# A change to a kernel

A Trainium2 kernel in Tile. Each change is traced through the code before it is run; then its result is given, and at the end why.

## The inputs

From the reference program:

~~~python
D_MODEL = 1024
BATCH = 1
SEQ = 128
DEPTH = 2
DEC_BATCH = 1
DEC_SEQ = 512
PAST_LEN = 256
GRID_W = 64
EPS = 1e-6
H_RET = 4
DK_RET = 64
DV_RET = 128
RET_W = H_RET * DV_RET
RET_CHUNK = 64
H_MLA = 8
Q_LORA = 384
KV_LORA = 256
D_NOPE = 64
D_ROPE = 32
D_VMLA = 64
MLA_W = H_MLA * D_VMLA
ROPE_BASE = 10000.0
Q_BLOCK = 128
F_GROUPS = 4
F_GROUP_W = 128
FOURIER_W = F_GROUPS * F_GROUP_W
N_BRANCH = 3
BRANCH_W = 512
SPLITS = [H_RET * DK_RET, H_RET * DK_RET, RET_W, RET_W,
          Q_LORA, KV_LORA, D_ROPE, MLA_W,
          FOURIER_W, FOURIER_W,
          N_BRANCH * D_MODEL]
IN_W = 256 + 256 + 512 + 512 + 384 + 256 + 32 + 512 + 512 + 512 + 3 * D_MODEL
kernel_name = "hybrid_diffusion_retention_mla_fourier_step"
_drawn_inputs = setup_inputs
def setup_inputs(seed: int = 0) -> dict:
    key = jax.random.key(seed)
    ks = jax.random.split(key, 20)
    f32 = jnp.float32
    nrm = lambda k, shape, s: jax.random.normal(k, shape, f32) * s
    gam = 1.0 - 2.0 ** (-5.0 - jnp.arange(H_RET, dtype=f32))
    logit = jnp.log(gam) - jnp.log1p(-gam)
    return {
        "x_prompt": nrm(ks[0], (BATCH, SEQ, D_MODEL), 1.0),
        "x_sample": nrm(ks[1], (DEC_BATCH, DEC_SEQ, D_MODEL), 1.0),
        "cache_ckv": nrm(ks[2], (DEC_BATCH, DEPTH, PAST_LEN, KV_LORA), 1.0),
        "cache_krope": nrm(ks[3], (DEC_BATCH, DEPTH, PAST_LEN, D_ROPE), 1.0),
        "state_ret": nrm(ks[4], (DEC_BATCH, DEPTH, 2, H_RET, DK_RET, DV_RET), 0.5),
        "c": nrm(ks[5], (DEC_BATCH, D_MODEL), 1.0),
        "c_ctx": nrm(ks[6], (D_MODEL,), 1.0),
        "norm_g": 1.0 + nrm(ks[7], (DEPTH, D_MODEL), 0.02),
        "w_mod": nrm(ks[8], (DEPTH, D_MODEL, 3 * D_MODEL), 0.3 * D_MODEL ** -0.5),
        "b_mod": nrm(ks[9], (DEPTH, 3 * D_MODEL), 0.01),
        "w_in": nrm(ks[10], (DEPTH, D_MODEL, IN_W), D_MODEL ** -0.5),
        "ret_decay_logit": logit[None, None, :] + nrm(ks[11], (DEPTH, 2, H_RET), 0.05),
        "q_norm_g": 1.0 + nrm(ks[12], (DEPTH, Q_LORA), 0.02),
        "w_q_up": nrm(ks[13], (DEPTH, Q_LORA, H_MLA * (D_NOPE + D_ROPE)), Q_LORA ** -0.5),
        "kv_norm_g": 1.0 + nrm(ks[14], (DEPTH, KV_LORA), 0.02),
        "w_kv_up": nrm(ks[15], (DEPTH, KV_LORA, H_MLA * (D_NOPE + D_VMLA)), KV_LORA ** -0.5),
        "w_branch": nrm(ks[16], (DEPTH, N_BRANCH, BRANCH_W, D_MODEL), BRANCH_W ** -0.5),
        "w_out": nrm(ks[17], (DEPTH, D_MODEL, D_MODEL), D_MODEL ** -0.5),
        "final_norm_g": 1.0 + nrm(ks[18], (D_MODEL,), 0.02),
    }
def setup_inputs(seed=0):
    import zlib
    import numpy as np
    out = dict(_drawn_inputs(seed))
    spreads = {}
    factors = {'cache_ckv': 8.0,
     'cache_krope': 8.0,
     'state_ret': 4.03,
     'q_norm_g': 8.0,
     'w_q_up': 5.618,
     'kv_norm_g': 2.993,
     'w_kv_up': 3.063,
     'final_norm_g': 2.898}
    for name, (base, spread) in spreads.items():
        noise = np.random.default_rng([zlib.crc32(name.encode()), seed]).standard_normal(out[name].shape)
        drawn = base * np.exp(spread * noise) if base else spread * noise
        out[name] = __import__('jax').numpy.asarray(drawn.astype(out[name].dtype))
    for name, factor in factors.items():
        out[name] = (out[name] * factor).astype(out[name].dtype)
    return out
~~~

## The kernel

This version passes the check below. Parts that the changes do not touch are left out, as marked.

~~~python
import numpy as np
from contextlib import ExitStack
import concourse.bass as bass
import concourse.tile as tile
from concourse import mybir
from concourse.masks import make_identity
F32 = mybir.dt.float32
F32R = mybir.dt.float32r
AF = mybir.ActivationFunctionType
ALU = mybir.AluOpType
AX = mybir.AxisListType
P = 128
D = 1024
NK = 8
T = 512
TP = 128
TT = 640
NT = 5
DEPTH = 2
EPS = 1e-6
PAST = 256
KEYS = PAST + TT
C_RQ, C_RK, C_RV, C_RZ, C_LAT = 0, 256, 512, 1024, 1536
C_MZ, C_FU, C_FZ, C_GL = 2208, 2720, 3232, 3744
SCALE = 96.0 ** -0.5
def build(nc, tc, A, O):
    PE, ACT, DVE, POOL = nc.tensor, nc.scalar, nc.vector, nc.gpsimd
    root = ExitStack()
    def pool(stack, name, bufs=1, **kw):
        return stack.enter_context(tc.tile_pool(name=name, bufs=bufs, reuse_waits="tile", **kw))
# ... lines 31 to 42 stand in the diff
        return sb.rearrange("p (h n) -> p h n", h=2)
    def split(hi, lo, src, scale=None, heng=None, leng=None):
        (heng or ACT)
        if scale is None:
            if heng is DVE or heng is POOL:
                heng.tensor_copy(hi, src)
            else:
                ACT.copy(hi, src)
            (leng or DVE).tensor_tensor(lo, src, hi.bitcast(F32), op=ALU.subtract)
        else:
            ACT.mul(hi, src, scale)
            DVE.scalar_tensor_tensor(lo, src, scale, hi.bitcast(F32), op0=ALU.mult, op1=ALU.subtract)
    def mm3(out, ah, al, bh, bl, first, last):
        PE.matmul(out, ah, bh, start=first, stop=False)
        PE.matmul(out, ah, bl, start=False, stop=False)
        PE.matmul(out, al, bh, start=False, stop=last)
    def wraw(view, a, n):
        raw = wp.tile([P, 1024], F32, name="raw", tag="raw", bufs=2)
        rv = raw[:, : a * n].rearrange("p (a n) -> p a n", a=a)
        nc.sync.dma_start(rv, view)
        return rv
    def wtiles(a, n):
        hi = wp.tile([P, 1024], F32R, name="wh", tag="wh", bufs=4)
        lo = wp.tile([P, 1024], F32R, name="wl", tag="wl", bufs=4)
        return (hi[:, : a * n].rearrange("p (a n) -> p a n", a=a),
                lo[:, : a * n].rearrange("p (a n) -> p a n", a=a))
    def wload(view, a, n):
        rv = wraw(view, a, n)
        hi, lo = wtiles(a, n)
        split(hi, lo, rv, leng=POOL)
        return hi, lo
    def rows(w, k0, nk, c0, n):
        return w[k0 * P:(k0 + nk) * P, c0:c0 + n].rearrange("(k p) n -> p k n", p=P)
    ident = cp.tile([P, P], F32, name="ident")
# ... lines 77 to 79 left out
    mhalf = cp.tile([P, 16], F32, name="mhalf")
# ... lines 81 to 95 left out
    lg = cp.tile([P, 16], F32, name="lg")
# ... lines 97 to 106 left out
    ACT.activation(cth, cT, AF.Tanh, scale=0.5)
    DVE.scalar_tensor_tensor(cth, cth, 1.0, cT, op0=ALU.add, op1=ALU.mult)
# ... lines 109 to 112 left out
    ACT.activation(ey, ab, AF.Exp, scale=-1.0)
    DVE.tensor_scalar(ab, ey, 2.0, None, op0=ALU.add)
    DVE.reciprocal(ab, ab)
    DVE.tensor_tensor(ey, ey, ab, op=ALU.mult)
    DVE.tensor_tensor(ab, ey, ey, op=ALU.mult)
    pl = cp.tile([P, 16], F32, name="pl")
    DVE.memset(pl, 1.0 / 19.0)
    for n in (17, 15, 13, 11, 9, 7, 5, 3, 1):
        DVE.tensor_tensor(pl, pl, ab, op=ALU.mult)
        DVE.tensor_scalar(pl, pl, 1.0 / n, None, op0=ALU.add)
# ... lines 123 to 131 stand in the diff
    ACT.activation(dec, dec, AF.Exp)
    modT = [cp.tile([P, 24, 2], F32, name=f"modT{l}") for l in range(DEPTH)]
    def mod(l, b, mp_, nk=2, bufs=2):
        ps = sm()
        for j in range(NK // nk):
            rv = mp_.tile([P, nk, 512], F32, name="mraw", tag="mraw", bufs=bufs)
            nc.sync.dma_start(rv, A["w_mod"][l].rearrange("(p k) n -> p k n", k=NK)[:, nk * j:nk * j + nk, 512 * b:512 * b + 512])
            for i in range(nk):
                k = nk * j + i
# ... lines 141 to 147 stand in the diff
            PE.matmul(po[:, 2 * j:2 * j + 2], mp[:, j * P:(j + 1) * P], sel, start=True, stop=True)
        bt = vT[:, 16 + 24 * l + 4 * b:20 + 24 * l + 4 * b]
        DVE.tensor_tensor(modT[l][:, 4 * b:4 * b + 4, :], po[:, 0:8].rearrange("p (n c) -> p n c", c=2),
                          bt.unsqueeze(2).to_broadcast([P, 4, 2]), op=ALU.add)
        if b in (2, 3):
            n0 = 4 * (b - 2)
# ... lines 154 to 156 left out
    hh = [hp.tile([P, TT], F32R, name=f"hh{k}") for k in range(NK)]
    hl = [hp.tile([P, TT], F32R, name=f"hl{k}") for k in range(NK)]
    om = [hp.tile([P, TT], F32, name=f"om{w}") for w in range(4)]
    xd = [[dp.tile([P, TT], F32, name=f"xd{l}_{d}") for d in range(NK)] for l in range(DEPTH)]
    def rms_bcast(tp, xts):
        S = tp.tile([P, TT], F32, name="nS", tag="nS", bufs=1)
# ... lines 163 to 169 left out
        ps = sm()
# ... lines 171 to 181 left out
    def make_h(l, tp, xts):
        R = rms_bcast(tp, xts)
        for d in range(NK):
            u = tp.tile([P, TT], F32, name="nu", tag="ntmp", bufs=2)
            for c, s in ((0, slice(0, T)), (1, slice(T, TT))):
                DVE.scalar_tensor_tensor(u[:, s], xts[d][:, s], modT[l][:, 8 + d, c:c + 1], R[:, s],
                                         op0=ALU.mult, op1=ALU.mult)
                bias = modT[l][:, d, c:c + 1]
# ... lines 190 to 192 left out
    PASSES = ((0, 0), (0, 1), (1, 0))
    def gemmT(ps, ws, xs, nk, first=True, last=True):
# ... lines 195 to 199 left out
    def inT(l, c0):
        w = wload(rows(A["w_in"][l], 0, NK, c0, P), NK, P)
        ps = big()
        gemmT(ps, w, (hh, hl), NK)
        return ps
    def inN(l, c0):
        ws = [wload(rows(A["w_in"][l], 4 * i, 4, c0, 256), 4, 256) for i in range(2)]
        for t in range(NT):
            ps = sm()
            ts_ = slice(t * P, (t + 1) * P)
            for k in range(NK):
# ... lines 211 to 221 stand in the diff
        for hf in range(2):
            c0 = C_LAT + 336 * hf
            pa = big()
            acc = [sm()[:, 0:336], sm()[:, 0:336], sm()[:, 0:336], pa[:, 0:336], pa[:, 512:848]]
            for k0, nk in ((0, 3), (3, 3), (6, 2)):
                wh, wl = wload(rows(A["w_in"][l], k0, nk, c0, 336), nk, 336)
# ... lines 228 to 240 left out
        DVE.tensor_scalar(ss[:, 1, :], ss[:, 1, :], 1.0 / 256, EPS, op0=ALU.mult, op1=ALU.add)
        POOL.tensor_tensor(ss, ss, mhalf[:, 0:10].rearrange("p (a b) -> p a b", a=2), op=ALU.pow)
        DVE.tensor_scalar(ss[:, 0, :], ss[:, 0, :], SCALE, None, op0=ALU.mult)
        gkv = ap.tile([P, 256], F32, name="gkv")
        nc.sync.dma_start(gkv, A["kv_norm_g"][l].partition_broadcast(P))
        ckh = ap.tile([P, 2, KEYS], F32R, name="ckh")
        ckl = ap.tile([P, 2, KEYS], F32R, name="ckl")
        kth = [ap.tile([96, KEYS], F32R, name=f"kth{i}") for i in range(3)]
# ... lines 249 to 255 stand in the diff
                nc.sync.dma_start(cn, A["cache_ckv"][0, l, kt * P:(kt + 1) * P, :])
                nc.sync.dma_start(kr[:, 64:96], A["cache_krope"][0, l, kt * P:(kt + 1) * P, :])
            else:
                t = kt - 2
                DVE.scalar_tensor_tensor(cn, lat[t][:, 384:640], ss[:, 1, t:t + 1], gkv, op0=ALU.mult, op1=ALU.mult)
                src = lat[t][:, 640:672]
# ... lines 262 to 276 left out
        for k in range(3):
            rv = wraw(A["w_q_up"][l, k * P:(k + 1) * P, :].unsqueeze(1), 1, 768)
            hi, lo = wtiles(1, 768)
# ... lines 280 to 302 left out
        wkv = []
        for k in range(2):
            rv = wraw(A["w_kv_up"][l, k * P:(k + 1) * P, :].unsqueeze(1), 1, 1024)
            hi, lo = wtiles(1, 1024)
            s = rv.rearrange("p a (h two e) -> p (a two) h e", two=2, e=64)
            hv = hi.rearrange("p a (two h e) -> p (a two) h e", two=2, e=64)
            lv = lo.rearrange("p a (two h e) -> p (a two) h e", two=2, e=64)
# ... lines 310 to 392 stand in the diff
        DVE.tensor_tensor(out, po[0:64, :n], tmp[:, :n], op=ALU.add)
    def softmax(ap, Sv, n, total):
        nm = ap.tile([P, 1], F32, name="nm", tag="nm", bufs=3)
        DVE.tensor_reduce(nm, Sv, axis=AX.XY if len(Sv.shape) == 3 else AX.X, op=ALU.max, negate=True)
        pt = ap.tile([P, 768], F32, name="pt", tag="pt", bufs=2)
        pv = h2(pt) if len(Sv.shape) == 3 else pt[:, :n]
        ACT.activation(pv, Sv, AF.Exp, bias=nm, accum_out=total)
        return pt
# ... lines 401 to 408 stand in the diff
                o = 16 * r + 8 * two
                i = 16 * r + 8 * (1 - two)
# ... lines 411 to 423 stand in the diff
        s0h = rp.tile([P, 4, P], F32R, name="s0h")
        s0l = rp.tile([P, 4, P], F32R, name="s0l")
        split(s0h, s0l, s0)
        vh = [rp.tile([P, 512], F32R, name=f"vh{t}") for t in range(NT)]
        vl = [rp.tile([P, 512], F32R, name=f"vl{t}") for t in range(NT)]
# ... lines 429 to 446 stand in the diff
            DVE.tensor_copy(kn, ps[:, :P])
            kw = rp.tile([P, 2, 2, 64], F32, name="kw", tag="kw", bufs=1)
            for e in range(2):
                for d in range(2):
                    DVE.tensor_scalar(kw[:, e, d, :], kn[:, 64 * e:64 * e + 64], dec[:, l, d, 2 * pr + e:2 * pr + e + 1],
                                      None, op0=ALU.mult)
            kwh = rp.tile([P, 2, P], F32R, name="kwh", tag="kwh", bufs=1)
            kwl = rp.tile([P, 2, P], F32R, name="kwl", tag="kwl", bufs=1)
# ... lines 455 to 538 stand in the diff
            un = [None] * 4
            for t, ps in inN(l, C_FU + 256 * ch):
                if t < 4:
                    un[t] = fp.tile([P, 256], F32, name=f"un{t}", tag=f"un{t}", bufs=2)
                    ACT.copy(un[t], ps)
                else:
# ... lines 545 to 551 stand in the diff
                    DVE.tensor_tensor(f, un[s], un[s + 2], op=op)
# ... lines 553 to 559 stand in the diff
                U = sm()
# ... lines 561 to 567 stand in the diff
                uh = fp.tile([P, 512], F32R, name="uh", tag="uh", bufs=2)
                ul = fp.tile([P, 512], F32R, name="ul", tag="ul", bufs=2)
                split(uh, ul, U, scale=1.0 / 256)
                V = big()
                Cs, Ss = (cf[0][:, 0, 0:P], cf[1][:, 0, 0:P]), (cf[0][:, 0, P:256], cf[1][:, 0, P:256])
                mm3(V[:, 0:256], Cs[0], Cs[1], uh[:, 0:256], ul[:, 0:256], True, True)
                mm3(V[:, 512:768], Ss[0], Ss[1], uh[:, 256:512], ul[:, 256:512], True, True)
# ... lines 575 to 585 left out
                Up = sm()
                mm3(Up[:, :256], uph[:, gs], upl[:, gs], tp_[0][:, 0, :], tp_[1][:, 0, :], True, True)
                split(upc[0][:, g, :], upc[1][:, g, :], Up[:, 0:P], scale=1.0 / 128)
                split(ups[0][:, g, :], ups[1][:, g, :], Up[:, P:256], scale=-1.0 / 128)
        Vp = sm()
        fl2 = lambda a: a.rearrange("p g n -> p (g n)")
        mm3(Vp, cf[0][:, 0, 0:P], cf[1][:, 0, 0:P], fl2(upc[0]), fl2(upc[1]), True, False)
# ... lines 593 to 598 stand in the diff
        for t in range(NT):
            PE.transpose(ps[:, t * P:(t + 1) * P], xn[t][:, d * P:(d + 1) * P], ident)
        xt = prep.tile([P, TT], F32, name=f"xt{d}")
        DVE.tensor_copy(xt, ps[:, :TT])
        nc.scalar.dma_start(xd[0][d], xt)
        xts.append(xt)
# ... lines 605 to 608 left out
    for l in range(DEPTH):
        with ExitStack() as s:
            attention(l, pool(s, f"at{l}"))
        s2 = ExitStack()
        rp2 = pool(s2, f"res{l}")
# ... lines 614 to 638 stand in the diff
                    if l == 1 and n == 0 and d in (2, 6):
                        mod(1, 4 + d // 4, gp)
# ... lines 641 to 647 stand in the diff
                    gemmT(ps, (wb[0][:, :, o:o + P], wb[1][:, :, o:o + P]), (brh, brl), 4)
                    if n == 0:
# ... lines 650 to 662 stand in the diff
                fj = xp.tile([P, P], F32, name="fj")
                yf = xp.tile([P, NT, D], F32, name="yf")
# ... lines 665 to 671 stand in the diff
                gemmT(ps, w, (mh, ml), NK)
                xt = (orr + off)[d]
                for c, a, b, o in ((0, 0, 320, 0), (0, 320, 512, 512), (1, 512, 640, 704)):
                    DVE.scalar_tensor_tensor(xt[:, a:b], ps[:, o:o + b - a], modT[l][:, 16 + d, c:c + 1], xo[:, a:b],
                                             op0=ALU.mult, op1=ALU.add)
                if l + 1 < DEPTH:
                    nc.scalar.dma_start(xd[l + 1][d], xt)
                else:
                    for t in range(NT):
                        pt = sm()
# ... lines 682 to 702 left out
def _constants():
    k = {}
    p = np.arange(128)
    sel = np.zeros((128, 2), np.float32)
    for j in range(4):
        for c in range(2):
            sel[32 * j + c, c] = 1.0
    k["k_sel"] = sel
# ... lines 711 to 717 stand in the diff
    cos, sin = [], []
    for pos in (i // 64, i % 64):
        ang = (pos.astype(f32)[:, None] * inv[None, :]).astype(np.float64)
        cos += [np.cos(ang), np.cos(ang)]
        sin += [-np.sin(ang), np.sin(ang)]
    k["k_rope"] = np.concatenate(cos + sin, 1).astype(f32)
    s = np.arange(256)[:, None]
    te = 2 * np.arange(128)[None, :]
# ... lines 726 to 734 left out
def _pack(inputs):
    arrays = {n: np.ascontiguousarray(a) for n, a in inputs.items()}
    rows = [arrays[n].reshape(-1, 128) for n in ("norm_g", "b_mod", "final_norm_g", "q_norm_g")]
# ... lines 738 to 740 left out
_OUTS = [("y_prompt", (1, 128, 1024)), ("y_sample", (1, 512, 1024)), ("new_ckv", (1, 2, 128, 256)),
         ("new_krope", (1, 2, 128, 32)), ("new_ret", (1, 2, 2, 4, 64, 128))]
def kernel(**inputs):
# ... lines 744 to 748 left out
    A = {n[3:]: nc.dram_tensor(n, a.shape, mybir.dt.from_np(a.dtype), kind="ExternalInput").ap()
         for n, a in arrays.items()}
    O = {n: nc.dram_tensor("out_" + n, s, F32, kind="ExternalOutput").ap() for n, s in _OUTS}
# ... lines 752 to 755 left out
~~~

## The check

Each version is built for the chip and then run in the instruction-level simulator with its race detector on. The run must end, and the outputs must be finite and agree with the reference within bounds. A version can fail by a data race, a semaphore race, a deadlock, NaN or inf, wrong values, a read of memory that it has not written, or a refusal by the build. The simulator fills memory that was never written with NaN and refuses most reads of bytes that still belong to an earlier tile. Tile gives a tile its slot at its first write; tiles of one tag take their slots in the order in which the code first writes them, while other ready work may be reordered; a deadlock over slots is found when the kernel is built.

## Change 1, to the kernel above

~~~diff
--- before.py
+++ after.py
@@ -31,12 +31,15 @@
     cp = pool(root, "cp")
     hp = pool(root, "hp")
     wp = pool(root, "wp", 4)
+    fl = pool(root, "fl", 2)
     pp = pool(root, "pp", 2, space=bass.MemoryType.PSUM)
     dp = pool(root, "dp", 1, space=bass.MemoryType.DRAM)
     def big():
         return pp.tile([P, 1024], F32, name="big", tag="big", bufs=2)
     def sm():
-        return pp.tile([P, 512], F32, name="sm", tag="sm", bufs=4)
+        return pp.tile([P, 512], F32, name="sm", tag="sm", bufs=3)
+    def fillp():
+        return pp.tile([P, 512], F32, name="fill", tag="fill", bufs=1)
     def halves(ps):
         return ps.rearrange("p (h n) -> p h n", h=2)[:, :, :320]
     def h2(sb):
@@ -123,9 +126,10 @@
     DVE.scalar_tensor_tensor(pl, pl, -2.0, ey, op0=ALU.mult, op1=ALU.mult)
     DVE.scalar_tensor_tensor(lg, lg, 0.0, pl, op0=ALU.min, op1=ALU.add)
     lgv = lg.rearrange("p (l d h) -> p l d h", l=2, d=2)
-    lgc = cp.tile([P, 2, 4], F32, name="lgc")
-    DVE.tensor_copy(lgc[0:64], lgv[0:64, :, 0, :])
-    DVE.tensor_copy(lgc[64:128], lgv[64:128, :, 1, :])
+    lgc = cp.tile([P, 2, 2, 2], F32, name="lgc")
+    lgp = lg.rearrange("p (l d h e) -> p l d h e", l=2, d=2, e=2)
+    for e in range(2):
+        DVE.tensor_copy(lgc[64 * e:64 * e + 64], lgp[64 * e:64 * e + 64, :, :, :, e])
     dec = cp.tile([P, 2, 2, 4], F32, name="dec")
     for d in range(2):
         DVE.tensor_scalar(dec[:, :, d, :], lgv[:, :, d, :], expo[:, d:d + 1], None, op0=ALU.mult)
@@ -141,7 +145,7 @@
                 g = 32 * (k % 4)
                 PE.matmul(ps[g:g + 32, :], cs[:, k, :], rv[:, i, :], start=(k < 4), stop=(k >= 4),
                           tile_position=(0, g))
-        mp = mp_.tile([P, 512], F32, name="mp", tag="mp", bufs=1)
+        mp = fl.tile([P, 512], F32, name="mp", tag="th", bufs=2)
         ACT.copy(mp, ps)
         po = sm()
         for j in range(4):
@@ -211,11 +215,16 @@
                 wh, wl = ws[k // 4]
                 mm3(ps[:, :256], hh[k][:, ts_], hl[k][:, ts_], wh[:, k % 4, :], wl[:, k % 4, :], k == 0, k == NK - 1)
             yield t, ps[:, :256]
-    def silu2(tp, l, c0):
-        z = halves(inT(l, c0))
-        th = tp.tile([P, TT], F32, name="th", tag="th", bufs=2)
-        ACT.activation(h2(th), z, AF.Tanh, scale=0.5)
-        DVE.scalar_tensor_tensor(h2(th), h2(th), 1.0, z, op0=ALU.add, op1=ALU.mult)
+    def silu2(l, c0):
+        w = wload(rows(A["w_in"][l], 0, NK, c0, P), NK, P)
+        th = fl.tile([P, TT], F32, name="th", tag="th", bufs=2)
+        for h in range(2):
+            ps = fillp()[:, :320]
+            hs = slice(320 * h, 320 * h + 320)
+            for k in range(NK):
+                mm3(ps, w[0][:, k, :], w[1][:, k, :], hh[k][:, hs], hl[k][:, hs], k == 0, k == NK - 1)
+            ACT.activation(th[:, hs], ps, AF.Tanh, scale=0.5)
+            DVE.scalar_tensor_tensor(th[:, hs], th[:, hs], 1.0, ps, op0=ALU.add, op1=ALU.mult)
         return th
     def attention(l, ap):
         lat = [ap.tile([P, 768], F32, name=f"lat{t}", tag="qn", bufs=5) for t in range(NT)]
@@ -249,7 +258,7 @@
         ktl = [ap.tile([96, KEYS], F32R, name=f"ktl{i}") for i in range(3)]
         krp = big()
         for kt in range(7):
-            cn = ap.tile([P, 256], F32, name="cn", tag="cn", bufs=2)
+            cn = ap.tile([P, 256], F32, name="cn", tag="ft", bufs=2)
             kr = ap.tile([P, 96], F32, name="kr", tag="kr", bufs=2)
             POOL.memset(kr[:, 0:64], 0.0)
             if kt < 2:
@@ -310,83 +319,117 @@
             split(hv, lv, s)
             wkv.append((hi[:, 0, :], lo[:, 0, :]))
         rsum = ap.tile([P, NT, 8], F32, name="rsum")
-        vt = [None] * 7
-        for hd in range(8):
-            if hd % 4 == 0:
-                for kt in range(7):
-                    ps = sm()
-                    for k in range(2):
-                        cs_ = slice(512 + 64 * hd, 512 + 64 * hd + 256)
-                        mm3(ps[:, :256], ckh[:, k, kt * P:(kt + 1) * P], ckl[:, k, kt * P:(kt + 1) * P],
-                            wkv[k][0][:, cs_], wkv[k][1][:, cs_], k == 0, k == 1)
-                    vt[kt] = ap.tile([P, 4, P], F32R, name=f"vt{kt}", tag=f"vt{kt}", bufs=1)
-                    split(vt[kt][:, :, 0:64], vt[kt][:, :, 64:128], ps[:, :256].rearrange("p (h e) -> p h e", h=4))
-            if hd % 2 == 0:
-                ps = big()
+        vt = [[None] * 7 for _ in range(2)]
+        qT = [None] * 8
+        pts = {}
+        def values(g):
+            for kt in range(7):
+                ps = sm()
                 for k in range(2):
-                    for i, (a, b) in enumerate(PASSES):
-                        for h in range(2):
-                            PE.matmul(ps[:, 512 * h:512 * h + 448], wkv[k][a][:, 64 * hd:64 * hd + 128],
-                                      (ckh, ckl)[b][:, k, 448 * h:448 * h + 448],
-                                      start=(k == 0 and i == 0), stop=(k == 1 and i == 2))
-                pv = ps.rearrange("p (h n) -> p h n", h=2)[:, :, :448]
-                for e in range(2):
-                    s = (hd + e) % 3
-                    split(h2(kth[s][0:64, :]), h2(ktl[s][0:64, :]), pv[64 * e:64 * e + 64])
-            kh, kl = kth[hd % 3], ktl[hd % 3]
+                    cs_ = slice(512 + 256 * g, 768 + 256 * g)
+                    mm3(ps[:, :256], ckh[:, k, kt * P:(kt + 1) * P], ckl[:, k, kt * P:(kt + 1) * P],
+                        wkv[k][0][:, cs_], wkv[k][1][:, cs_], k == 0, k == 1)
+                v = ap.tile([P, 4, P], F32R, name=f"vt{kt}", tag=f"vt{kt}", bufs=1)
+                split(v[:, :, 0:64], v[:, :, 64:128], ps[:, :256].rearrange("p (h e) -> p h e", h=4))
+                vt[g][kt] = v
+        def keys(hd):
+            ps = big()
+            for k in range(2):
+                for i, (a, b) in enumerate(PASSES):
+                    for h in range(2):
+                        PE.matmul(ps[:, 512 * h:512 * h + 448], wkv[k][a][:, 64 * hd:64 * hd + 128],
+                                  (ckh, ckl)[b][:, k, 448 * h:448 * h + 448],
+                                  start=(k == 0 and i == 0), stop=(k == 1 and i == 2))
+            pv = ps.rearrange("p (h n) -> p h n", h=2)[:, :, :448]
+            for e in range(2):
+                s = (hd + e) % 3
+                split(h2(kth[s][0:64, :]), h2(ktl[s][0:64, :]), pv[64 * e:64 * e + 64])
+        def queries(hd):
             ps = big()
             for t in range(NT):
                 PE.transpose(ps[0:96, t * P:(t + 1) * P], qn[t][:, 96 * hd:96 * hd + 96], ident)
             qh = ap.tile([96, TT], F32R, name="qh", tag="qh", bufs=2)
             ql = ap.tile([96, TT], F32R, name="ql", tag="ql", bufs=2)
             split(qh, ql, ps[0:96, :TT])
+            qT[hd] = (qh, ql)
+        def scores(hd, t):
+            S = big()
+            for i, (a, b) in enumerate(PASSES):
+                for h in range(2):
+                    PE.matmul(S[:, 512 * h:512 * h + 384], qT[hd][a][:, t * P:(t + 1) * P],
+                              (kth, ktl)[b][hd % 3][:, 384 * h:384 * h + 384], start=(i == 0), stop=(i == 2))
+            return softmax(ap, S.rearrange("p (h n) -> p h n", h=2)[:, :, :384], 768, rsum[:, t, hd:hd + 1])
+        def turn(hd, t, pt):
+            if t % 2 == 0:
+                pts[hd, t // 2] = tuple([ap.tile([P, 3, 256], F32R, name=f"{n}{i}", tag=n, bufs=4) for i in range(2)]
+                                        for n in ("pth", "ptl"))
+            pth, ptl = pts[hd, t // 2]
+            for i in range(2):
+                tp_ = sm()
+                for c in range(3):
+                    kt = 3 * i + c
+                    PE.transpose(tp_[:, c * P:(c + 1) * P], pt[:, kt * P:(kt + 1) * P], ident)
+                qs_ = slice((t % 2) * P, (t % 2) * P + P)
+                split(pth[i][:, :, qs_], ptl[i][:, :, qs_], tp_[:, 0:384].rearrange("p (c n) -> p c n", c=3))
+        def mix(hd, qb):
+            po = sm()
+            for kt in range(6):
+                for b in range(2):
+                    PE.matmul(po[:, :256], vt[hd // 4][kt][:, hd % 4, :], pts[hd, qb][b][kt // 3][:, kt % 3, :],
+                              start=(kt == 0 and b == 0), stop=(kt == 5 and b == 1))
             orow = slice(64 * (hd % 2), 64 * (hd % 2) + 64)
-            for qb in range(2):
-                pth = [ap.tile([P, 3, 256], F32R, name=f"pth{i}", tag="pth", bufs=4) for i in range(2)]
-                ptl = [ap.tile([P, 3, 256], F32R, name=f"ptl{i}", tag="ptl", bufs=4) for i in range(2)]
-                for qi in range(2):
-                    qs_ = slice((2 * qb + qi) * P, (2 * qb + qi + 1) * P)
-                    S = big()
-                    for i, (a, b) in enumerate(PASSES):
-                        for h in range(2):
-                            PE.matmul(S[:, 512 * h:512 * h + 384], (qh, ql)[a][:, qs_],
-                                      (kh, kl)[b][:, 384 * h:384 * h + 384], start=(i == 0), stop=(i == 2))
-                    Sv = S.rearrange("p (h n) -> p h n", h=2)[:, :, :384]
-                    pt = softmax(ap, Sv, 768, rsum[:, 2 * qb + qi, hd:hd + 1])
-                    for i in range(2):
-                        tp_ = sm()
-                        for c in range(3):
-                            kt = 3 * i + c
-                            PE.transpose(tp_[:, c * P:(c + 1) * P], pt[:, kt * P:(kt + 1) * P], ident)
-                        split(pth[i][:, :, qi * P:(qi + 1) * P], ptl[i][:, :, qi * P:(qi + 1) * P],
-                              tp_[:, 0:384].rearrange("p (c n) -> p c n", c=3))
-                po = sm()
-                for kt in range(6):
-                    for b in range(2):
-                        PE.matmul(po[:, :256], vt[kt][:, hd % 4, :], (pth, ptl)[b][kt // 3][:, kt % 3, :],
-                                  start=(kt == 0 and b == 0), stop=(kt == 5 and b == 1))
-                fold(ap, om[hd // 2][orow, 256 * qb:256 * qb + 256], po, 256)
+            fold(ap, om[hd // 2][orow, 256 * qb:256 * qb + 256], po, 256)
+        def prompt(hd):
+            qh, ql = qT[hd]
             S = sm()
             for i, (a, b) in enumerate(PASSES):
-                PE.matmul(S[:, :P], (qh, ql)[a][:, T:TT], (kh, kl)[b][:, 768:896], start=(i == 0), stop=(i == 2))
+                PE.matmul(S[:, :P], (qh, ql)[a][:, T:TT], (kth, ktl)[b][hd % 3][:, 768:896], start=(i == 0), stop=(i == 2))
             pt = softmax(ap, S[:, :P], P, rsum[:, 4, hd:hd + 1])
             tp_ = sm()
             PE.transpose(tp_[:, :P], pt[:, :P], ident)
-            pph = ap.tile([P, P], F32R, name="pph", tag="pph", bufs=1)
-            ppl = ap.tile([P, P], F32R, name="ppl", tag="ppl", bufs=1)
+            pph = ap.tile([P, P], F32R, name="pph", tag="kr", bufs=2)
+            ppl = ap.tile([P, P], F32R, name="ppl", tag="kr", bufs=2)
             split(pph, ppl, tp_[:, :P])
             po = sm()
             for b in range(2):
-                PE.matmul(po[:, :P], vt[6][:, hd % 4, :], (pph, ppl)[b], start=(b == 0), stop=(b == 1))
-            fold(ap, om[hd // 2][orow, T:TT], po, P)
-            if hd % 2 == 1:
-                DVE.reciprocal(rsum[:, :, hd - 1:hd + 1], rsum[:, :, hd - 1:hd + 1])
-                rb = ap.tile([P, NT, 2, 64], F32, name="rb2", tag="pt", bufs=2)
-                POOL.tensor_copy(rb, rsum[:, :, hd - 1:hd + 1].unsqueeze(3).to_broadcast([P, NT, 2, 64]))
-                ps = big()
-                for t in range(NT):
-                    PE.transpose(ps[:, t * P:(t + 1) * P], rb[:, t].rearrange("p h n -> p (h n)"), ident)
-                DVE.tensor_tensor(om[hd // 2], om[hd // 2], ps[:, :TT], op=ALU.mult)
+                PE.matmul(po[:, :P], vt[hd // 4][6][:, hd % 4, :], (pph, ppl)[b], start=(b == 0), stop=(b == 1))
+            fold(ap, om[hd // 2][64 * (hd % 2):64 * (hd % 2) + 64, T:TT], po, P)
+        def gate(w):
+            rs_ = rsum[:, :, 2 * w:2 * w + 2]
+            DVE.reciprocal(rs_, rs_)
+            rb = ap.tile([P, NT, 2, 64], F32, name="rb2", tag="pt", bufs=2)
+            POOL.tensor_copy(rb, rs_.unsqueeze(3).to_broadcast([P, NT, 2, 64]))
+            ps = big()
+            for t in range(NT):
+                PE.transpose(ps[:, t * P:(t + 1) * P], rb[:, t].rearrange("p h n -> p (h n)"), ident)
+            DVE.tensor_tensor(om[w], om[w], ps[:, :TT], op=ALU.mult)
+            z = silu2(l, C_MZ + P * w)
+            DVE.scalar_tensor_tensor(om[w], om[w], 0.5, z, op0=ALU.mult, op1=ALU.mult)
+        queries(0)
+        keys(0)
+        values(0)
+        prev = None
+        for hd in range(8):
+            for t in range(4):
+                pt = scores(hd, t)
+                if prev is not None:
+                    turn(*prev)
+                    if prev[1] % 2 == 1:
+                        mix(prev[0], prev[1] // 2)
+                prev = (hd, t, pt)
+                if t == 1 and hd < 7:
+                    queries(hd + 1)
+                    if hd % 2 == 1:
+                        keys(hd + 1)
+                if t == 3:
+                    prompt(hd)
+                if t == 0 and hd == 4:
+                    values(1)
+            if hd % 2 == 1 and hd > 1:
+                gate(hd // 2 - 1)
+        turn(*prev)
+        mix(prev[0], 1)
+        gate(3)
     def fold(ap, out, po, n):
         tmp = ap.tile([64, 256], F32, name="ft", tag="ft", bufs=2)
         ACT.copy(tmp[:, :n], po[64:128, :n])
@@ -401,8 +444,8 @@
     def rot(ap, out, src, t, nh):
         cosv = rope[:, t, 0:32].unsqueeze(1).to_broadcast([P, nh, 32])
         sinv = rope[:, t, 32:64].rearrange("p (r two f) -> p r two f", r=2, two=2)
-        a = ap.tile([P, 8, 32], F32, name="ra", tag="ra", bufs=1)
-        b = ap.tile([P, 8, 32], F32, name="rb", tag="rb", bufs=1)
+        a = ap.tile([P, 8, 32], F32, name="ra", tag="pt", bufs=2)
+        b = ap.tile([P, 8, 32], F32, name="rb", tag="pt", bufs=2)
         POOL.tensor_tensor(a[:, :nh], src, cosv, op=ALU.mult)
         for r in range(2):
             for two in range(2):
@@ -411,13 +454,13 @@
                 POOL.tensor_tensor(b[:, :nh, o:o + 8], src[:, :, i:i + 8],
                                    sinv[:, r, two].unsqueeze(1).to_broadcast([P, nh, 8]), op=ALU.mult)
         POOL.tensor_tensor(out, a[:, :nh], b[:, :nh], op=ALU.add)
-    def retention(l, rp, orr):
+    def retention(l, rp, orr, spare):
         dpos = rp.tile([P, 896], F32, name="dpos")
         dneg = rp.tile([P, 896], F32, name="dneg")
         nc.sync.dma_start(dpos, A["k_delta"][0])
         nc.sync.dma_start(dneg, A["k_delta"][1])
-        pos = rp.tile([P, T], F32, name="pos")
-        nc.sync.dma_start(pos, A["k_pos"])
+        pos = rp.tile([P, 2, T], F32, name="pos")
+        nc.sync.dma_start(pos, A["k_pos"].partition_broadcast(P))
         s0 = rp.tile([P, 4, P], F32, name="s0", tag="pf", bufs=2)
         for d in range(2):
             nc.sync.dma_start(s0[64 * d:64 * d + 64], A["state_ret"][0, l, d].rearrange("h k v -> k h v"))
@@ -429,18 +472,28 @@
         def values(g):
             for t, ps in inN(l, C_RV + 256 * g):
                 split(vh[t][:, 256 * g:256 * g + 256], vl[t][:, 256 * g:256 * g + 256], ps)
-        for pr in range(2):
-            psq = inT(l, C_RQ + P * pr)
+        pair = [None] * 2
+        head = {}
+        outp = {}
+        def load_pair(pr):
+            ps = inT(l, C_RQ + P * pr)
+            qf = spare[pr]
+            ACT.copy(h2(qf), halves(ps))
             qh = rp.tile([P, TT], F32R, name="rqh", tag="rqh", bufs=2)
             ql = rp.tile([P, TT], F32R, name="rql", tag="rql", bufs=2)
-            split(h2(qh), h2(ql), halves(psq))
-            psk = inT(l, C_RK + P * pr)
+            split(qh, ql, qf)
+            ps = inT(l, C_RK + P * pr)
             kh = rp.tile([P, TT], F32R, name="rkh", tag="rkh", bufs=2)
             kl = rp.tile([P, TT], F32R, name="rkl", tag="rkl", bufs=2)
-            split(h2(kh), h2(kl), halves(psk), scale=0.125)
+            split(h2(kh), h2(kl), halves(ps), scale=0.125)
             kp = rp.tile([P, P], F32, name="kp", tag="kp", bufs=1)
-            ACT.mul(kp, psk[:, 704:832], 0.125)
-            values(pr)
+            ACT.mul(kp, ps[:, 704:832], 0.125)
+            E = rp.tile([P, 2, T], F32, name="E", tag="E", bufs=1)
+            for d in range(2):
+                ACT.activation(E[:, d, :], pos[:, d, :], AF.Exp, scale=lgc[:, l, d, pr:pr + 1])
+            pair[pr] = (qf, qh, ql, kh, kl, kp, E)
+        def states(pr):
+            kp = pair[pr][5]
             ps = sm()
             PE.transpose(ps[:, :P], kp, ident)
             kn = rp.tile([P, P], F32, name="kn", tag="kp", bufs=1)
@@ -455,84 +508,109 @@
             split(kwh, kwl, kw.rearrange("p e d k -> p e (d k)"))
             for e in range(2):
                 hd = 2 * pr + e
-                r0 = 64 * e
-                rs = slice(r0, r0 + 64)
                 vs = slice(P * hd, P * hd + P)
                 ps = sm()
                 mm3(ps[:, :P], kwh[:, e, :], kwl[:, e, :], vh[4][:, vs], vl[4][:, vs], True, True)
-                st = rp.tile([P, P], F32, name="st", tag="st", bufs=2)
+                st = rp.tile([P, P], F32, name="st", tag="st", bufs=1)
                 ACT.copy(st, ps[:, :P])
                 for d in range(2):
-                    nc.scalar.dma_start(O["new_ret"][0, l, d, hd], st[64 * d:64 * d + 64, :])
-                strip = rp.tile([P, 896], F32, name="strip", tag="strip", bufs=1)
-                i0 = 8 * l + hd
-                DVE.tensor_scalar(strip, dpos, lg[:, i0:i0 + 1], None, op0=ALU.mult)
-                DVE.scalar_tensor_tensor(strip, dneg, lg[:, i0 + 4:i0 + 5], strip, op0=ALU.mult, op1=ALU.add)
-                ACT.activation(strip, strip, AF.Exp)
-                POOL.tensor_tensor(strip[:, 384:512], strip[:, 384:512], ident, op=ALU.add)
-                E = rp.tile([P, T], F32, name="E", tag="E", bufs=1)
-                ACT.activation(E, pos, AF.Exp, scale=lgc[:, l, hd:hd + 1])
-                qf = rp.tile([P, T], F32, name="qf", tag="qf", bufs=1)
-                for d in range(2):
-                    ds_ = slice(64 * d, 64 * d + 64)
-                    for c0, c1, o in ((0, 320, 0), (320, 512, 512)):
-                        DVE.tensor_tensor(qf[ds_, c0:c1], psq[rs, o:o + c1 - c0], E[ds_, c0:c1], op=ALU.mult)
-                qsh = rp.tile([P, T], F32R, name="qsh", tag="qsh", bufs=1)
-                qsl = rp.tile([P, T], F32R, name="qsl", tag="qsl", bufs=1)
-                split(qsh, qsl, qf)
-                po = big()
-                mm3(po[:, :T], s0h[:, hd, :], s0l[:, hd, :], qsh, qsl, True, False)
-                for jt in range(4):
-                    js = slice(jt * P, (jt + 1) * P)
-                    S = sm()
-                    mm3(S, kh[rs, js], kl[rs, js], qh[rs, 0:T], ql[rs, 0:T], True, True)
-                    pf = rp.tile([P, T], F32, name="pf", tag="pf", bufs=2)
-                    DVE.tensor_tensor(pf, S, strip[:, 384 - P * jt:896 - P * jt], op=ALU.mult)
-                    ph = rp.tile([P, T], F32R, name="ph", tag="ph", bufs=2)
-                    pl_ = rp.tile([P, T], F32R, name="pl_", tag="pl_", bufs=2)
-                    split(ph, pl_, pf)
-                    mm3(po[:, :T], vh[jt][:, vs], vl[jt][:, vs], ph, pl_, False, jt == 3)
-                S = sm()
-                mm3(S[:, :P], kh[rs, T:TT], kl[rs, T:TT], qh[rs, T:TT], ql[rs, T:TT], True, True)
-                pf = rp.tile([P, T], F32, name="pf", tag="pf", bufs=2)
-                DVE.tensor_tensor(pf[:, :P], S[:, :P], strip[:, 384:512], op=ALU.mult)
-                ph = rp.tile([P, T], F32R, name="ph", tag="ph", bufs=2)
-                pl_ = rp.tile([P, T], F32R, name="pl_", tag="pl_", bufs=2)
-                split(ph[:, :P], pl_[:, :P], pf[:, :P])
-                mm3(po[:, T:TT], vh[4][:, vs], vl[4][:, vs], ph[:, :P], pl_[:, :P], True, True)
-                of = rp.tile([P, TT], F32, name="of", tag="of", bufs=1)
-                ACT.copy(of, po[:, :TT])
-                pn = big()
-                st6 = rp.tile([P, NT, 6], F32, name="st6", tag="st6", bufs=1)
-                mv = rp.tile([P, NT, 2], F32, name="mv", tag="mv", bufs=1)
-                for t in range(NT):
-                    PE.transpose(pn[:, t * P:(t + 1) * P], of[:, t * P:(t + 1) * P], ident)
-                for t in range(NT):
-                    DVE.bn_stats(st6[:, t, :], pn[:, t * P:(t + 1) * P])
-                    DVE.bn_aggr(mv[:, t, :], st6[:, t, :])
-                rs5 = rp.tile([P, NT], F32, name="rs5", tag="rs5", bufs=1)
-                nm5 = rp.tile([P, NT], F32, name="nm5", tag="nm5", bufs=1)
-                POOL.tensor_scalar(rs5, mv[:, :, 1], EPS, None, op0=ALU.add)
-                POOL.tensor_tensor(rs5, rs5, mhalf[:, 0:NT], op=ALU.pow)
-                DVE.scalar_tensor_tensor(nm5, mv[:, :, 0], -1.0, rs5, op0=ALU.mult, op1=ALU.mult)
-                nn = rp.tile([P, TT], F32, name="nn", tag="of", bufs=1)
-                for t in range(NT):
-                    ACT.activation(nn[:, t * P:(t + 1) * P], pn[:, t * P:(t + 1) * P], AF.Identity,
-                                   bias=nm5[:, t:t + 1], scale=rs5[:, t:t + 1])
-                pt = big()
-                for t in range(NT):
-                    PE.transpose(pt[:, t * P:(t + 1) * P], nn[:, t * P:(t + 1) * P], ident)
-                ACT.copy(orr[hd], pt[:, :TT])
+                    nc.sync.dma_start(O["new_ret"][0, l, d, hd], st[64 * d:64 * d + 64, :])
+        def prepare(hd):
+            strip = rp.tile([P, 896], F32, name="strip", tag="strip", bufs=2)
+            i0 = 8 * l + hd
+            DVE.tensor_scalar(strip, dpos, lg[:, i0:i0 + 1], None, op0=ALU.mult)
+            DVE.scalar_tensor_tensor(strip, dneg, lg[:, i0 + 4:i0 + 5], strip, op0=ALU.mult, op1=ALU.add)
+            ACT.activation(strip, strip, AF.Exp)
+            POOL.tensor_tensor(strip[:, 384:512], strip[:, 384:512], ident, op=ALU.add)
+            qf, E = pair[hd // 2][0], pair[hd // 2][6]
+            rs = slice(64 * (hd % 2), 64 * (hd % 2) + 64)
+            qd = rp.tile([P, T], F32, name="qd", tag="pf", bufs=2)
+            for d in range(2):
+                DVE.tensor_tensor(qd[64 * d:64 * d + 64], qf[rs, :T], E[rs, d, :], op=ALU.mult)
+            qsh = rp.tile([P, T], F32R, name="qsh", tag="qsh", bufs=1)
+            qsl = rp.tile([P, T], F32R, name="qsl", tag="qsl", bufs=1)
+            split(qsh, qsl, qd)
+            head[hd] = (strip, qsh, qsl)
+        def score(hd, jt):
+            _, qh, ql, kh, kl, _, _ = pair[hd // 2]
+            strip = head[hd][0]
+            rs = slice(64 * (hd % 2), 64 * (hd % 2) + 64)
+            js = slice(jt * P, (jt + 1) * P)
+            c0, n, m0 = (0, T, 384 - P * jt) if jt < 4 else (T, P, 384)
+            S = sm()
+            mm3(S[:, :n], kh[rs, js], kl[rs, js], qh[rs, c0:c0 + n], ql[rs, c0:c0 + n], True, True)
+            pf = rp.tile([P, T], F32, name="pf", tag="pf", bufs=2)
+            DVE.tensor_tensor(pf[:, :n], S[:, :n], strip[:, m0:m0 + n], op=ALU.mult)
+            ph = rp.tile([P, T], F32R, name="ph", tag="ph", bufs=2)
+            pl_ = rp.tile([P, T], F32R, name="pl_", tag="pl_", bufs=2)
+            split(ph[:, :n], pl_[:, :n], pf[:, :n])
+            return ph[:, :n], pl_[:, :n]
+        def mix(hd, jt, p):
+            vs = slice(P * hd, P * hd + P)
+            if jt == 0:
+                outp[hd] = big()
+            po = outp[hd]
+            if jt < 4:
+                mm3(po[:, :T], vh[jt][:, vs], vl[jt][:, vs], p[0], p[1], jt == 0, False)
+            else:
+                mm3(po[:, T:TT], vh[4][:, vs], vl[4][:, vs], p[0], p[1], True, True)
+            if jt == 3:
+                mm3(po[:, :T], s0h[:, hd, :], s0l[:, hd, :], head[hd][1], head[hd][2], False, True)
+        def norm(hd):
+            of = rp.tile([P, TT], F32, name="of", tag="of", bufs=1)
+            ACT.copy(of, outp[hd][:, :TT])
+            pn = big()
+            st6 = rp.tile([P, NT, 6], F32, name="st6", tag="st6", bufs=1)
+            mv = rp.tile([P, NT, 2], F32, name="mv", tag="mv", bufs=1)
+            for t in range(NT):
+                PE.transpose(pn[:, t * P:(t + 1) * P], of[:, t * P:(t + 1) * P], ident)
+            for t in range(NT):
+                DVE.bn_stats(st6[:, t, :], pn[:, t * P:(t + 1) * P])
+                DVE.bn_aggr(mv[:, t, :], st6[:, t, :])
+            rs5 = rp.tile([P, NT], F32, name="rs5", tag="rs5", bufs=1)
+            nm5 = rp.tile([P, NT], F32, name="nm5", tag="nm5", bufs=1)
+            POOL.tensor_scalar(rs5, mv[:, :, 1], EPS, None, op0=ALU.add)
+            POOL.tensor_tensor(rs5, rs5, mhalf[:, 0:NT], op=ALU.pow)
+            DVE.scalar_tensor_tensor(nm5, mv[:, :, 0], -1.0, rs5, op0=ALU.mult, op1=ALU.mult)
+            nn = rp.tile([P, TT], F32, name="nn", tag="of", bufs=1)
+            for t in range(NT):
+                ACT.activation(nn[:, t * P:(t + 1) * P], pn[:, t * P:(t + 1) * P], AF.Identity,
+                               bias=nm5[:, t:t + 1], scale=rs5[:, t:t + 1])
+            z = silu2(l, C_RZ + P * hd)
+            pt = big()
+            for t in range(NT):
+                PE.transpose(pt[:, t * P:(t + 1) * P], nn[:, t * P:(t + 1) * P], ident)
+            DVE.scalar_tensor_tensor(orr[hd], pt[:, :TT], 0.5, z, op0=ALU.mult, op1=ALU.mult)
+        load_pair(0)
+        prepare(0)
+        values(0)
+        prev = None
+        for hd in range(4):
+            for jt in range(5):
+                p = score(hd, jt)
+                if prev is not None:
+                    mix(*prev)
+                prev = (hd, jt, p)
+                if jt == 1 and hd == 0:
+                    states(0)
+                    load_pair(1)
+                    values(1)
+                if jt == 1 and hd == 2:
+                    states(1)
+                if jt == 2 and hd < 3:
+                    prepare(hd + 1)
+                if jt == 1 and hd > 0:
+                    norm(hd - 1)
+        mix(*prev)
+        norm(3)
     def fourier(l, fp, of):
         def table(name, src, a, n):
-            raw = wraw(src, a, n)
+            raw = fp.tile([P, a, n], F32, name="traw", tag="traw", bufs=2)
+            nc.sync.dma_start(raw, src)
             hi = fp.tile([P, a, n], F32R, name=name + "h")
             lo = fp.tile([P, a, n], F32R, name=name + "l")
-            split(hi, lo, raw)
+            split(hi, lo, raw, leng=POOL)
             return hi, lo
-        teo = [table(f"te{i}", A["k_dft"][i].rearrange("(a p) n -> p a n", p=P), 2, 256) for i in range(2)]
-        tp_ = table("tpr", A["k_dftp"].unsqueeze(1), 1, 256)
-        cf = table("tcf", A["k_dftf"].unsqueeze(1), 1, 256)
         upc = [fp.tile([P, 4, P], F32R, name=f"upc{i}") for i in range(2)]
         ups = [fp.tile([P, 4, P], F32R, name=f"ups{i}") for i in range(2)]
         for ch in range(2):
@@ -545,7 +623,11 @@
                     uph = fp.tile([P, 256], F32R, name="uph", tag="uph", bufs=2)
                     upl = fp.tile([P, 256], F32R, name="upl", tag="upl", bufs=2)
                     split(uph, upl, ps)
-            fl = []
+            if ch == 0:
+                teo = [table(f"te{i}", A["k_dft"][i].rearrange("(a p) n -> p a n", p=P), 2, 256) for i in range(2)]
+                tp_ = table("tpr", A["k_dftp"].unsqueeze(1), 1, 256)
+                cf = table("tcf", A["k_dftf"].unsqueeze(1), 1, 256)
+            fd = []
             for i, op in ((0, ALU.add), (1, ALU.subtract)):
                 for s in range(2):
                     f = fp.tile([P, 256], F32, name="ff", tag="ff", bufs=2)
@@ -553,7 +635,7 @@
                     fh = fp.tile([P, 256], F32R, name=f"fh{i}{s}", tag=f"fh{i}{s}", bufs=2)
                     fw = fp.tile([P, 256], F32R, name=f"fw{i}{s}", tag=f"fw{i}{s}", bufs=2)
                     split(fh, fw, f)
-                    fl.append((fh, fw))
+                    fd.append((fh, fw))
             for gg in range(2):
                 g = 2 * ch + gg
                 gs = slice(gg * P, (gg + 1) * P)
@@ -561,7 +643,7 @@
                 Uv = U.rearrange("p (a e n) -> p e a n", a=2, e=2)
                 for i in range(2):
                     for s in range(2):
-                        fh, fw = fl[2 * i + s]
+                        fh, fw = fd[2 * i + s]
                         mm3(Uv[:, i], fh[:, gs], fw[:, gs],
                             teo[i][0][:, s, :].rearrange("p (a n) -> p a n", a=2),
                             teo[i][1][:, s, :].rearrange("p (a n) -> p a n", a=2), s == 0, s == 1)
@@ -593,6 +675,8 @@
         mm3(Vp, cf[0][:, 0, P:256], cf[1][:, 0, P:256], fl2(ups[0]), fl2(ups[1]), False, True)
         for g in range(4):
             DVE.tensor_copy(of[g][:, T:TT], Vp[:, g * P:(g + 1) * P])
+            z = silu2(l, C_FZ + P * g)
+            DVE.scalar_tensor_tensor(of[g], of[g], 0.5, z, op0=ALU.mult, op1=ALU.mult)
     xts = []
     for d in range(NK):
         ps = big()
@@ -614,25 +698,21 @@
         orr = [rp2.tile([P, TT], F32, name=f"or{w}") for w in range(4)]
         off = [rp2.tile([P, TT], F32, name=f"of{w}") for w in range(4)]
         with ExitStack() as s:
-            retention(l, pool(s, f"re{l}"), orr)
+            retention(l, pool(s, f"re{l}"), orr, off)
         with ExitStack() as s:
             fourier(l, pool(s, f"fo{l}"), off)
         s3 = ExitStack()
         mgp = pool(s3, f"mg{l}")
         mg = [mgp.tile([P, TT], F32, name=f"mg{d}") for d in range(NK)]
+        mh = [mgp.tile([P, TT], F32R, name=f"mh{d}") for d in range(NK)]
+        ml = [mgp.tile([P, TT], F32R, name=f"ml{d}") for d in range(NK)]
         with ExitStack() as s:
             gp = pool(s, f"ga{l}")
-            for n, (idx, src, cz) in enumerate(((1, om, C_MZ), (0, orr, C_RZ), (2, off, C_FZ))):
-                brh, brl = [], []
+            for n, (idx, src) in enumerate(((1, om), (0, orr), (2, off))):
+                brh = [gp.tile([P, TT], F32R, name=f"bh{w}", tag=f"bh{w}", bufs=1) for w in range(4)]
+                brl = [gp.tile([P, TT], F32R, name=f"bl{w}", tag=f"bl{w}", bufs=1) for w in range(4)]
                 for w in range(4):
-                    z = silu2(gp, l, cz + P * w)
-                    b = gp.tile([P, TT], F32, name="bf", tag="bf", bufs=2)
-                    DVE.scalar_tensor_tensor(b, src[w], 0.5, z, op0=ALU.mult, op1=ALU.mult)
-                    bh = gp.tile([P, TT], F32R, name=f"bh{w}", tag=f"bh{w}", bufs=1)
-                    bl = gp.tile([P, TT], F32R, name=f"bl{w}", tag=f"bl{w}", bufs=1)
-                    split(bh, bl, b)
-                    brh.append(bh)
-                    brl.append(bl)
+                    split(brh[w], brl[w], src[w])
                 for d in range(NK):
                     if l == 0 and d in (2, 6):
                         mod(*((0, 4), (0, 5), (1, 2), (1, 0), (1, 3), (1, 1))[2 * n + d // 4], gp)
@@ -641,7 +721,7 @@
                     if d % 2 == 0:
                         wb = wload(rows(A["w_branch"][l, idx], 0, 4, P * d, 256), 4, 256)
                     gl = halves(inT(l, C_GL + D * idx + P * d))
-                    th = gp.tile([P, TT], F32, name="tg", tag="tg", bufs=2)
+                    th = fl.tile([P, TT], F32, name="tg", tag="th", bufs=2)
                     ACT.activation(h2(th), gl, AF.Tanh, scale=0.5)
                     ps = big()
                     o = P * (d % 2)
@@ -650,13 +730,11 @@
                         DVE.scalar_tensor_tensor(h2(mg[d]), h2(th), 1.0, halves(ps), op0=ALU.add, op1=ALU.mult)
                     else:
                         DVE.scalar_tensor_tensor(h2(th), h2(th), 1.0, halves(ps), op0=ALU.add, op1=ALU.mult)
-                        POOL.tensor_tensor(mg[d], mg[d], th, op=ALU.add)
+                        (DVE if n == 2 else POOL).tensor_tensor(mg[d], mg[d], th, op=ALU.add)
+                    if n == 2:
+                        split(mh[d], ml[d], mg[d], scale=0.5)
         with ExitStack() as s:
             xp = pool(s, f"xo{l}")
-            mh = [xp.tile([P, TT], F32R, name=f"mh{d}") for d in range(NK)]
-            ml = [xp.tile([P, TT], F32R, name=f"ml{d}") for d in range(NK)]
-            for d in range(NK):
-                split(mh[d], ml[d], mg[d], scale=0.5)
             xts = []
             if l + 1 == DEPTH:
                 fsq = xp.tile([P, NT, NK], F32, name="fsq")
@@ -665,7 +743,7 @@
                 fg = xp.tile([P, D], F32, name="fg")
                 nc.sync.dma_start(fg, A["final_norm_g"].partition_broadcast(P))
             for d in range(NK):
-                xo = xp.tile([P, TT], F32, name="xo", tag="xo", bufs=2)
+                xo = om[d % 4]
                 nc.sync.dma_start(xo, xd[l][d])
                 w = wload(rows(A["w_out"][l], 0, NK, P * d, P), NK, P)
                 ps = big()
@@ -711,7 +789,7 @@
     delta = (np.arange(896)[None, :] - 384 - p[:, None]).astype(np.float32)
     k["k_delta"] = np.stack([np.maximum(delta, 0), np.maximum(-delta, 0)])
     i = np.arange(512)
-    k["k_pos"] = np.concatenate([np.tile(i + 1, (64, 1)), np.tile(512 - i, (64, 1))]).astype(np.float32)
+    k["k_pos"] = np.stack([i + 1, 512 - i]).astype(np.float32)
     k["k_expo"] = np.stack([127 - p, p], 1).astype(np.float32)
     f32 = np.float32
     inv = np.power(f32(10000.0), -(np.arange(8, dtype=f32) / f32(8)), dtype=f32)
~~~

### Trace

1. The hunks in order.
 - Pools: new SBUF pool `fl`; PSUM tag `sm` goes 4 to 3 and a tag `fill` with 1 buffer is added.
 - `lgc` becomes [P, layer, direction, pair].
 - `mp` in `mod` moves to `fl` tag `th`.
 - `silu2` uses `fillp()` in two halves of 320.
 - `cn` takes tag `ft`.
 - Attention becomes a software pipeline with `gate`; `pph`/`ppl` take tag `kr`, and `ra`/`rb` take tag `pt`.
 - Retention: `pos` [P,2,T], `spare`, one `E` per pair, and a pipeline with `prepare/score/mix/norm`.
 - Fourier: tables loaded later with their own raw tag; `fl` renamed `fd`; gate inside.
 - Output: `mh`/`ml` move to `mgp`, `tg` to `fl`, `xo` becomes `om[d % 4]`.
 - `k_pos` becomes [2,512].

2. PSUM space. `big` is 2 x 2 banks, `sm` 3, `fill` 1: 8 banks, exactly the 8 the Trainium skill gives in its PSUM page. The latent step takes `sm()` three times plus one `big`, so three buffers suffice for that list. `mod` holds `ps` and `po`: two. Lines 228 to 240 are left out.

3. `lgc`. `lg` is (l d h) with h = (pair, e). Rows 64e to 64e+63 get `lgp[..., e]`, shape [64,2,2,2], matching `lgc`. `E[:, d, :]` scales `pos[:, d, :]` by `lgc[:, l, d, pr:pr+1]`; row group e therefore carries head 2pr+e. Direction 0 goes with i+1 and direction 1 with 512-i, as the old stacked halves did. Both halves are written before use. `partition_broadcast(P)` on [2,512] gives [P,2,512], the tile's shape.

4. `silu2`. Half h writes `fillp()[:, :320]`, k=0 starts and k=7 stops; Tanh and the DVE op then read it. Half 1 waits for that release. DVE has one PSUM input. 2 x 320 = 640 fills `th`. Each caller consumes `z` in its next DVE instruction or soon after, and `mp` and `tg` also release in order. Two `th` slots cannot form a cycle.

5. Attention keys: does a refill overwrite a live head? `keys(0)` fills slots 0,1. At hd=1, t=1, `keys(2)` fills slots 2,0; head 0 ended with `prompt(0)`. At hd=3, heads 4,5 go to 1,2 while head 3 keeps 0. At hd=5, heads 6,7 go to 0,1 while head 5 keeps 2. Closed. `qh` has two buffers for heads hd and hd+1.

6. Values. `values(1)` is traced at hd=4, t=0, after `turn(3,3)` and `mix(3,1)`; `prompt(3)` came at hd=3, t=3. So every reader of `vt[0]` precedes the replacement, and `mix(4,0)` and `prompt(4)` come later.

7. Tag `pt`, 2 buffers. Around the end of hd=3: pt(3,3) is held until `turn`, traced after `scores(4,0)`. Meanwhile the order is prompt's pt, `rb2`, pt(4,0). Can these three share the other slot? Each is released by PE transposes that depend on nothing later: prompt's pt by its transpose, `rb2` by `gate`'s transposes. Slots come from a free pool, so pt(4,0) is granted and then pt(3,3) is freed. `ra` and `rb` die inside `rot`. `pth`/`ptl` need two of each per query block with four slots. `pph` and `ppl` fill both `kr` slots and are freed by `mix` in the same `prompt`.

8. `gate(w)`. `gate(0)` runs at the end of hd=3; `mix(1,1)` was traced at hd=2. `gate(1)` at hd=5 follows `mix(3,1)`, `gate(2)` at hd=7 follows `mix(5,1)`, and `gate(3)` follows the final `mix`. At `gate(0)` two of the four `wh`/`wl` buffers are held by `wkv`, leaving two for `silu2`. The factor 0.5 times z stands once per branch, and the old multiplication in the `ga` loop is gone.

9. Retention, `qsh` with 1 buffer: `prepare(1)` is traced at hd=0, jt=2, but `mix(0,3)` reads the old `qsh` at jt=4. Is that a deadlock? The copy into qsh(1) waits, and qd(1) keeps one `pf` slot. pf(0,3) uses the other; its split, `ph`, and `mix(0,3)` need nothing from `prepare(1)`. That releases qsh(0). Other ready work may pass the blocked copy, so no cycle.

10. `E` with 1 buffer: `load_pair(1)` writes E(1) before `prepare(1)` reads E(0) in trace order. E(1) waits for qd(1), which needs only `off[0]`, E(0), and a `pf` slot freed by the earlier scores. E(1) is first needed by `prepare(2)`. No cycle. The handles stay distinct in `pair[pr]`.

11. `kp`, 1 buffer: kp(0), kn(0), kp(1), kn(1) is the trace order, and each is read before the next write. `states(1)` reads `vh[4]` columns 256 to 511 from `values(1)`, traced at hd=0.

12. `big` in retention at hd=1, jt=1: outp[0] and outp[1] are both live. `norm(0)` copies outp[0] to `of`, `pn` takes that slot, `nn` frees `pn`, and `pt` takes it. outp[1] is not needed to move. The group in `po[:, :T]` opens at jt=0 and ends with the state product; `po[:, T:TT]` starts at byte 2048, another bank. `load_pair(1)` runs its two `inT` results through the one free buffer.

13. `qd`: both inputs start at partition 64e, output at 64d. The Vector page's warning concerns differing input quadrants, so it does not apply. `spare` is `off[0..1]`, fully written by `ACT.copy(h2(qf), halves(ps))`, last read in `prepare(3)`, and then rewritten by Fourier.

14. Fourier and output. The tables are built in ch=0 before the `gg` loop. `split(..., leng=POOL)` works on SBUF. `of[g][:, :T]` is written in lines left out; the T:TT part is printed just above the gate. `om` is last read by the n=0 splits before it serves as `xo`; reuse at d+4 is a tracked write after read.

15. SBUF in bytes. Base: `wp` 40960, `fl` 5120, `hp` 51200 = 97280.
 - Merge: `rp2` 20480, `mgp` 61440, `gp` 20480 + 8192: 207872.
 - Attention: visible tiles about 110800, so about 208100; its net growth is 5120 - 2048 - 2048 - 1024 + 256 = 256.
 - Retention: 90880 + 20480 + 97280 = 208640.
 - Output: `xo` out and `fl` in cancel.
 Against about 208 KiB = 212992, retention leaves about 4350 for `cp`. The passing attention form already bounded `cp` near 5.1 KB. The printed `cp` tiles (`ident` 512, `modT` 384, the small 64-byte ones) are well under, but `rope`, `cs` and others are declared in left-out lines, so the sum cannot be completed. A refusal stays possible, not shown.

16. No printed line leads to a failure. The riskiest new access is qsh(1) with one buffer, closed because `mix(0,3)` depends on nothing that waits for qsh(1). The remaining risk is first space in retention, then a slot cycle. The forecast is that it passes.

Verdict before the run: it passes the check (chance of passing: 77 in 100).

### Result

The version passed the check.

## Why change 1 passed

A near version deadlocked:

~~~text
DeadlockException: Deadlock detected!
Tile vt0_1855 (needed by I-1856, InstTensorCopy from kernel.py::53) is waiting for a slot of tag 'vt0' (without tag= or offset=, a tile's tag is its name) of pool 'at0' (bufs=1); all of that tag's slots are held by vt0_1131.
Tile vt1_1865 (needed by I-1866, InstTensorCopy from kernel.py::53) is waiting for a slot of tag 'vt1' (without tag= or offset=, a tile's tag is its name) of pool 'at0' (bufs=1); all of that tag's slots are held by vt1_1141.
[cut]
~~~

From that version to this one:

~~~diff
--- before.py
+++ after.py
@@ -424,6 +424,6 @@
                 if t == 3:
                     prompt(hd)
-                    if hd == 3:
-                        values(1)
+                if t == 0 and hd == 4:
+                    values(1)
             if hd % 2 == 1 and hd > 1:
                 gate(hd // 2 - 1)
~~~

The easiest place to break is the single buffer of each `vt{kt}` tag: `values(1)` can write only after the last reader of `vt[0]`. For `vt0` to `vt5` that reader is `mix(3, 1)`, delayed one step by `prev`: it is traced at `hd` 4, `t` 0, after `scores(4, 0)` and `turn(3, 3)`. The line `if t == 0 and hd == 4:` stands after that `turn` and `mix`, so nothing needed to free the old tiles lies behind the new ones.

The near version called `values(1)` after `prompt(3)`, at `hd` 3, `t` 3. `prompt(3)` reads only `vt[0][6]`; `mix(3, 1)` was still to come. The message shows this: the new `vt0_1855` and `vt1_1865` wait for slots held by `vt0_1131` and `vt1_1141`. The other half is likely, since the message is cut: `values` takes seven `sm` tiles, three slots exist, and their results cannot be copied out without `vt` slots. `turn(3, 3)` needs later `sm` tiles, and `mix(3, 1)` needs `turn(3, 3)`, so the holders never release.

The rule comes from the check's text and the message: a tag's tiles are first written in code order, and a slot cycle is found while building. No program results, so nothing reaches a chip.

The trace in hindsight. The forecast was right. Step 6 decided it: `turn(3,3)` and `mix(3,1)` precede `values(1)`, and `prompt(3)` came earlier, so the readers of `vt[0]` are all traced before the replacement. It did not note that the waiting values would also hold the three `sm` slots.

One detail is false: step 7 says that `pph` and `ppl` are freed by `mix`, but `prompt` does not call `mix`; its own last matmuls into `po` read and free them. The conclusion of step 7 stands. The recount agrees: attention growth 256 bytes, merge 207872, retention 208640, and about 4,200 left of about 212,800.

Step 15 could not finish its sum because some `cp` tiles are left out; the pass settles that space sufficed. The pass also settles the slot doubts of steps 7, 9 and 12 for the build. Step 4's "cannot form a cycle" was asserted with little tracing.

To carry over. When a loop is software-pipelined so that a consumer runs one step late, place each refill of a single-buffer tag after that delayed consumer if the consumer needs something that the refill would hold while it waits, and check which shared PSUM slots that would be.
